# A change to a kernel

A Trainium2 kernel in raw Bass. Each change is traced through the code before it is run; then its result is given, and at the end why.

## The inputs

From the reference program:

~~~python
D_MODEL = 1024
BATCH = 1
SEQ = 256
DEPTH = 2
MEM_LEN = 256
HEAD_DIM = 64
SELF_WIDTH = 3 * D_MODEL // 4
N_MOBA_HEADS = SELF_WIDTH // HEAD_DIM
N_DIFF_HEADS = SELF_WIDTH // (2 * HEAD_DIM)
N_MEM_HEADS = 4
MEM_WIDTH = N_MEM_HEADS * HEAD_DIM
A_IN = 3 * SELF_WIDTH + MEM_WIDTH
B_IN = SELF_WIDTH + MEM_WIDTH
D_FF = 4 * D_MODEL
MOBA_BLOCK = 256
MOBA_TOPK = 3
Q_BLOCK = 128
MOBA_Q_CHUNK = 32
ROPE_THETA = 10000.0
EPS = 1e-6
NEG = -1e30
N_A_LAYERS = DEPTH // 2
N_B_LAYERS = DEPTH - N_A_LAYERS
N_HEADS = 16
HEAD_DIM_2 = D_MODEL // N_HEADS
D_FF_2 = ((8 * D_MODEL // 3 + 127) // 128) * 128
CONV_WIDTH = 3
CHUNK = 64
N_A_LAYERS_2 = DEPTH // 2
N_B_LAYERS_2 = DEPTH - N_A_LAYERS_2
RMS_EPS = 1e-6
FORGET_BIAS = 3.0
_drawn_inputs = setup_inputs
def setup_inputs(seed=0):
    out = dict(first_inputs(seed))
    for name, value in second_inputs(seed + 1).items():
        if name != "x":
            out[name + "_2"] = value
    return out
def setup_inputs(seed=0):
    import zlib
    import numpy as np
    out = dict(_drawn_inputs(seed))
    spreads = {}
    factors = {'a_lambda': 4.633,
     'a_subln': 2.685,
     'a_mem_norm': 8.0,
     'kv_norm': 6.894,
     'b_norm_attn': 8.0,
     'b_mem_norm': 8.0,
     'b_norm_mlp': 3.401,
     'fox_pre_g_2': 2.785}
    for name, (base, spread) in spreads.items():
        noise = np.random.default_rng([zlib.crc32(name.encode()), seed]).standard_normal(out[name].shape)
        drawn = base * np.exp(spread * noise) if base else spread * noise
        out[name] = __import__('jax').numpy.asarray(drawn.astype(out[name].dtype))
    for name, factor in factors.items():
        out[name] = (out[name] * factor).astype(out[name].dtype)
    return out
~~~

## The kernel

This version passes the check below. Parts that the changes do not touch are left out, as marked.

~~~python
import math
from contextlib import ExitStack
import numpy as np
import concourse.bass as bass
from concourse import mybir
P = 128
D = 1024
TOK = 256
KT = D // P
HEAD = 64
SELF_W = 3 * D // 4
MEM_W = D - SELF_W
# ... lines 13 to 29 left out
VALUE_GROUPS = {"in_a": (512, 256), "in_b": (512, 256), "in_sb": (512, 512), "in_fox": (512, 512)}
# ... lines 31 to 37 left out
def stream_plan():
    plan, unit, tile = {}, 0, 0
    for name, tiles, ks in GEMMS:
        body = RING if len(ks) == 1 else 2
        values = sum(VALUE_GROUPS.get(name, ())) // P
# ... lines 43 to 48 left out
    units, first = [], 0
# ... lines 50 to 58 left out
def attention_plan():
    plan, n, t, tiles, plain = {}, 0, 0, 0, 0
# ... lines 61 to 75 left out
def build_program(nc, ins, out):
# ... lines 77 to 82 left out
    with ctx:
        def sb(name, shape, dt=f32):
            return ctx.enter_context(nc.sbuf_tensor(name, shape, dt))
        def sem(name):
            return ctx.enter_context(nc.semaphore(name))
# ... lines 88 to 94 left out
        h2_hi = sb("h2_hi", [P, KT, TOK], f32r)
        h2_lo = sb("h2_lo", [P, KT, TOK], f32r)
        H = sb("H", [P, KT, TOK])
        ZM = sb("ZM", [P, KT, TOK])
        mv_tok = sb("mv_tok", [P, 2, 2, MEM_W])
# ... lines 100 to 104 left out
        ones = sb("ones_sb", [P, TOK])
# ... lines 106 to 122 left out
        sumsq = sb("sumsq", [P, TOK])
# ... lines 124 to 126 left out
        rstd_mem = sb("rstd_mem", [P, TOK])
# ... lines 128 to 131 left out
        with ExitStack() as mlp:
            def mlp_sb(name, shape, dt=f32):
                return mlp.enter_context(nc.sbuf_tensor(name, shape, dt))
# ... lines 135 to 138 left out
        x_tok = ZM[:].rearrange("p k t -> p (k t)").rearrange("p (a f) -> p a f", a=2)
# ... lines 140 to 148 left out
        size_buf = H[:].rearrange("p (b two) t -> p b (two t)", two=2)
# ... lines 150 to 152 left out
        o_hi = sb("o_hi", [P, KT, TOK], f32r)
        o_lo = sb("o_lo", [P, KT, TOK], f32r)
        v_tok = sb("v_tok", [P, 2, D])
        s_buf = sb("s_buf", [P, 4, 2 * TOK])
# ... lines 157 to 162 stand in the diff
        f_p, f_sum = c_buf[:, 1, 0:TOK], c_buf[:, 1, TOK:2 * TOK]
        f_rows = nc.dram_tensor("f_rows", (HEADS2, TOK), f32, kind="Internal").ap()
        bank = [ctx.enter_context(nc.psum_tensor(f"bank{b}", [P, 2 * TOK], f32)) for b in range(8)]
        consts_in = sem("consts_in")
# ... lines 167 to 180 left out
        sq_done = sem("sq_done")
        sum_done = sem("sum_done")
# ... lines 183 to 235 left out
        f_ready = sem("f_ready")
        out_done = sem("out_done")
        xr_done = sem("xr_done")
        xr_out = sem("xr_out")
# ... lines 240 to 245 stand in the diff
        y_rstd = sem("y_rstd")
        x_new = sem("x_new")
        x_squared = sem("x_squared")
        x_mean_ready = sem("x_mean_ready")
        xt_done = sem("xt_done")
        block = ctx.enter_context(nc.Block())
        OPERANDS = {"mem_a": (0, 1), "in_a": (8, 1), "mem_b": (16, 1), "up_a": (24, 1), "in_b": (32, 2),
                    "q_b": (33, 2), "up_b": (48, 1), "in_sb": (56, 1), "up_sb": (64, 1), "in_fox": (72, 2),
                    "q_fox": (73, 2), "up_fox": (88, 1)}
        GAIN_OF = {"mem_a": "a_mem_norm", "mem_b": "b_mem_norm", "in_a": "a_norm_attn", "up_a": "a_norm_mlp",
# ... lines 256 to 258 left out
        NORMS = {n: i for i, n in enumerate(
            ["in_a", "mem_a", "up_a", "in_b", "up_b", "in_sb", "final", "up_sb",
             "in_fox", "up_fox"])}
        MS_AFTER = {"in_a": 3, "up_a": 1, "in_b": 2, "up_b": 1, "in_sb": 3, "up_sb": 1, "in_fox": 3,
# ... lines 263 to 271 left out
        LAST_TILE = {name: plan[name]["tiles"] - plan[name]["values"] - 1 for name in ("in_b", "in_sb")}
# ... lines 273 to 330 left out
            return plan[name]["tiles"] - plan[name]["values"] + (plan["mem_b"]["tiles"] if name == "in_a" else 0)
        def fused(name, tile, step, lags, tail={}):
            tiles, pairs = fused_tiles(name), len(attention_units(name)) // 2
# ... lines 334 to 348 left out
        def _(sp):
            sp.dma_start(gains[:], ins["gains"]).then_inc(gains_in, 16)
            halves = [slice(h * KT // 2, (h + 1) * KT // 2) for h in range(2)]
            def opening():
                w = ins["w_mem_a"]
                sp.dma_start(raw[:, 0, FIRST], w[0, :, FIRST]).then_inc(first_in, 16)
                sp.dma_start(ZM[:, halves[0], :], ins["mem"][:, halves[0], :]).then_inc(mem_in[0], 16)
                sp.dma_start(raw[:, 0, FIRST.stop:], w[0, :, FIRST.stop:]).then_inc(raw_in[0], 16)
                sp.dma_start(ZM[:, halves[1], :], ins["mem"][:, halves[1], :]).then_inc(mem_in[1], 16)
# ... lines 358 to 361 left out
                sp.dma_start(ones[:], ins["ones"]).then_inc(ones_in, 16)
# ... lines 363 to 367 left out
            def rotate(name, j):
# ... lines 369 to 373 left out
                for piece in range(4):
                    src, dst = 32 * (piece ^ 1), 32 * piece
                    sp.dma_start(ROT[dst:dst + 32, at:at + 2, :],
                                 Z[src:src + 32, 2 + 2 * j:4 + 2 * j, :]).then_inc(rot_in[pair % 2], 16)
# ... lines 378 to 437 left out
        def _(pe):
            n_ms, n_vt = [0], [0]
            def values(name):
                g = plan[name]
                token = name in TOKEN_NORMS
                if token:
                    first_rows(name)
                elif name != "in_a":
                    pe.wait_ge(tile_out, g["tile"] - 1)
                for s, (group, _, width, k_tiles) in enumerate(value_units(name)):
                    if name == "in_a" and k_tiles.start == 0:
                        pe.wait_ge(tile_out, 2 * group + 2)
                    if token and group == 1 and k_tiles.start == 0:
                        pe.wait_ge(h_lo, operand_count("q_fox", 0, 0, KT - 1))
                    pe.wait_ge(lo_ready, g["unit"] + s + 1)
                    slot = (g["unit"] + s) % RING
                    for at, k in enumerate(k_tiles):
                        if group == 0:
                            pe.wait_ge(h_hi, operand_count(name, 0, 0, k))
                        w = slice(at * width, (at + 1) * width)
                        ahead = name in ("in_b", "in_sb") and group == 0 and k == 0
                        if ahead:
                            pe.wait_ge(h_lo, operand_count(name, 0, 0, k))
                        for tt in range(2):
                            dst, tokens = bank[2 * group + tt][:, 0:width], slice(tt * P, (tt + 1) * P)
                            if ahead and tt == 1:
                                nc.tensor.matmul(bank[0][:, 0:width], h1_lo[:, k, 0:P], in_turns(w_hi[:, slot, w]),
                                                 start=False, stop=False)
                                pe.wait_ge(tile_out, g["tile"])
                            nc.tensor.matmul(dst, h1_hi[:, k, tokens], in_turns(w_hi[:, slot, w]), start=k == 0, stop=False)
                            nc.tensor.matmul(dst, h1_hi[:, k, tokens], in_turns(w_lo[:, slot, w]), start=False, stop=False)
                        if group == 0:
                            pe.wait_ge(h_lo, operand_count(name, 0, 0, k))
                        for tt in range(1 if ahead else 0, 2):
                            dst, tokens = bank[2 * group + tt][:, 0:width], slice(tt * P, (tt + 1) * P)
                            last = nc.tensor.matmul(dst, h1_lo[:, k, tokens], in_turns(w_hi[:, slot, w]), start=False,
                                                    stop=k == KT - 1)
                        if token and group == 0:
                            next_rows(name, k)
                    last.then_inc(units_done, 1)
                    if s == MS_AFTER[name]:
                        mean_square(columns=True)
                    if name == "in_sb" and s == MS_AFTER[name]:
                        final_mean_square()
                    if name == "in_sb" and s == 6:
                        residual_half(0)
# ... lines 484 to 580 left out
            def out_part(name, s, k_tiles):
                g = plan[name]
                slot, dst = (g["unit"] + s) % RING, bank[OUT_BANK[s]][:, 0:TOK]
                for k in k_tiles:
                    if k == MEMORY_K[0]:
# ... lines 586 to 588 left out
                        else:
                            pe.wait_ge(s_out, heads["diff" if name == "out_a" else "moba"][-1]["n"] + 1)
# ... lines 591 to 601 left out
                for s in range(RING, g["tiles"]):
# ... lines 603 to 611 left out
            def gemm(name, src_hi, src_lo, operand_tile=None):
# ... lines 613 to 644 left out
                def together():
                    units = MS_AFTER[name] + 1
                    first_rows(name)
                    for k in range(KT):
                        pe.wait_ge(h_hi, operand_count(name, 0, 0, k))
                        w = slice(k * P, (k + 1) * P)
                        for s in range(units):
# ... lines 652 to 654 left out
                            dst, slot = bank[s][:, 0:TOK], (g["unit"] + s) % RING
# ... lines 656 to 658 left out
                        for s in range(units):
                            dst, slot = bank[s][:, 0:TOK], (g["unit"] + s) % RING
# ... lines 661 to 665 left out
                    mean_square()
                    pe.wait_ge(lo_ready, g["unit"] + units + 1)
                    pe.wait_ge(tile_out, g["tile"] + units - banks + 1)
                    keep_warm(ones, 1)
# ... lines 670 to 678 left out
            def mean_square(columns=False):
                norm = list(NORMS)[n_ms[0]]
                if norm in TOKEN_NORMS:
                    pe.wait_ge(x_mean_ready, TOKEN_NORMS.index(norm) + 1)
                    pe.wait_ge(rstd_ready, n_ms[0])
                    for tt in range(2):
                        last = nc.tensor.matmul(bank[7][:, tt * P:(tt + 1) * P],
# ... lines 686 to 688 left out
                    n_ms[0] += 1
                    return
                pe.wait_ge(sum_done, KT * (n_ms[0] + 1 + (norm == "in_sb")))
                if n_ms[0]:
# ... lines 693 to 700 stand in the diff
                last.then_inc(ms_done, 1)
                n_ms[0] += 1
            def final_mean_square():
                nc.tensor.matmul(bank[6][:, 0:TOK], ones[:, 0:P], rstd_mem[:], start=True, stop=True).then_inc(ms_done, 1)
                n_ms[0] += 1
            def keep_warm(src, count, at=6):
                for _ in range(count):
                    nc.tensor.matmul(bank[at][:, 0:TOK], src[:, 0:P], src[:], start=True, stop=True)
            def transpose_values(src, first, tiles):
                for j in range(first, first + tiles, 2):
                    if n_vt[0]:
                        pe.wait_ge(vt_out, n_vt[0])
                    for tt in range(2):
                        for jj in range(2):
                            last = nc.tensor.transpose(bank[6][:, tt * TOK + jj * P:tt * TOK + (jj + 1) * P],
                                                       src[:, j + jj, tt * P:(tt + 1) * P], ident[:])
                    last.then_inc(vt_done, 1)
                    n_vt[0] += 1
            def attention(name):
# ... lines 720 to 722 left out
                def operands(u):
                    j = u["j"]
                    if u["mem"]:
                        return (Z[:, j, :], ZM[:, 4 * layer + j, :], mv_tok[:, layer],
# ... lines 727 to 731 left out
                def scores(two):
                    w0, _ = geometry(two[0])
                    q, k, _, ready = operands(two[0])
                    pe.wait_ge(*ready)
                    if two[0]["n"]:
                        pe.wait_ge(s_out, two[0]["n"])
# ... lines 738 to 763 left out
                def outputs(two):
                    emitting = [u for u in two if u["emits"]]
                    diff, mem, v = two[1]["diff"], two[1]["mem"], operands(two[1])[2]
                    pe.wait_ge(t_out, two[1]["t"] + 1)
                    if two[1]["tile"] >= 2:
                        pe.wait_ge(*left_bank(two[1]["tile"] - 2))
# ... lines 770 to 782 left out
                def sub_square(u):
# ... lines 784 to 787 left out
                    nc.tensor.matmul(bank[2][:, j % 2 * TOK:(j % 2 + 1) * TOK], ones[:, 0:P], square[:, j % 2, :],
# ... lines 789 to 811 left out
            gemm("mem_a", a_hi, a_lo)
            values("in_a")
            pe.wait_ge(h_lo, operand_count("mem_b", 0, 0, KT - 1))
            def memory_values():
                pe.wait_ge(consts_in, 16 * len(CONSTS))
                pe.wait_ge(mem_scaled, 4)
# ... lines 818 to 824 stand in the diff
                   (10, 0): lambda: (out_part("out_a", 0, (3,)), out_part("out_a", 1, (3,))),
                   (10, 1): lambda: out_part("out_a", 2, (6, 7, 0))})
            out_tiles("out_a", [(2, (1, 2, 3)), (0, (4,)), (1, (4,)), (2, (4,)), (3, (6, 7, 0, 1)), (0, (5,)),
                                (1, (5,)), (2, (5,)), (3, (2, 3, 4, 5))])
            gemm("up_a", h2_hi, h2_lo)
            gemm("down_a", a_hi, a_lo)
            values("in_b")
            transpose_values(ZM, 6, 2)
            pe.wait_ge(h_lo, operand_count("q_b", 0, 0, KT - 1))
            fused("in_b", lambda s: query_key_tile("in_b", s, *((h1_hi, h1_lo) if s > 2 and s % 2
                                                                else (h2_hi, h2_lo))), attention("in_b"), 2,
# ... lines 836 to 842 left out
            gemm("up_b", h2_hi, h2_lo)
            gemm("down_b", a_hi, a_lo)
            values("in_sb")
# ... lines 846 to 852 left out
            gemm("up_sb", h2_hi, h2_lo)
            token_gemm("down_sb", a_hi, a_lo, gated("up_sb"))
            values("in_fox")
            pe.wait_ge(wf_split, 2)
            for k in range(KT):
                dst = bank[6][:, 0:TOK]
# ... lines 859 to 870 left out
        def run_projection(eng, name, lead, split, before=None, after=None, middle=None, opening=()):
# ... lines 872 to 921 left out
        def _(act):
            steps, n_norm, n_vt, n_columns, early = [0], [0], [0], [0], set()
            def link(instruction):
                steps[0] += 1
                instruction.then_inc(act_step, 1)
                act.wait_ge(act_step, steps[0])
# ... lines 928 to 939 left out
            def squared(norm, src, i, per, k, signal=None):
                n = KT * NORMS[norm] + k
                if n >= 2:
                    act.wait_ge(sum_done, i * per + (n - 1))
                nc.scalar.activation(square[:, k % 2, :], src, ACT.Square).then_inc(sq_done, 1)
            def both_squared(src, root, i, per, k):
                n = KT * NORMS["in_sb"] + k
                act.wait_ge(sum_done, i * per + (n - 1))
                nc.scalar.activation(square[:, 0, :], src, ACT.Square, scale=root).then_inc(sq_done, 1)
                act.wait_ge(sum_done, i * per + n)
                nc.scalar.activation(square[:, 1, :], src, ACT.Square).then_inc(sq_done, 1)
# ... lines 951 to 1030 left out
                for s in range(g["tiles"]):
# ... lines 1032 to 1038 left out
            def relu(name):
                base, first_tile = PRODUCTS[name], plan[name]["tile"]
                def tile(i, done, b, first):
                    act.wait_ge(tile_out, i * 4 + (first_tile + b + 1))
                    nc.scalar.activation(a_hi[:, i * 4 + b, :], u_buf[:, b, :], ACT.Square).then_inc(a_hi_ready, 1)
# ... lines 1044 to 1073 left out
            def norm_scale(columns=False):
                act.wait_ge(ms_done, n_norm[0] + 1)
                token = list(NORMS)[n_norm[0]] in TOKEN_NORMS
                scale = 1.0 if token else 1.0 / D
                eps = joint_eps if n_norm[0] == NORMS["in_sb"] else eps_col[:]
                dst = rstd_mem if n_norm[0] in (NORMS["mem_a"], NORMS["final"]) else rstd
                src = bank[6 if n_norm[0] == NORMS["final"] else 7][:, 0:TOK]
                if columns:
                    act.wait_ge(v_out, VALUE_PIECES * n_columns[0])
                    n_columns[0] += 1
                    link(nc.scalar.activation(log_ms_col[:], x_mean if token else bank[7][:, TOK:TOK + 2], ACT.Ln,
                                              scale=scale, bias=eps))
                    nc.scalar.activation(rstd_col[:], log_ms_col[:], ACT.Exp, scale=-0.5).then_inc(col_ready, 1)
                if n_norm[0] == NORMS["final"]:
                    act.wait_ge(rstd_ready, n_norm[0])
                link(nc.scalar.activation(log_ms[:], src, ACT.Ln, scale=scale, bias=eps))
# ... lines 1090 to 1099 left out
            def gate_high():
                act.wait_ge(wf_in, 16)
                nc.scalar.copy(wf_hi[:],
                               H[:, 0:KT // 2, :].rearrange("p a (b c) -> p (a b) c", c=P)).then_inc(wf_split, 1)
# ... lines 1104 to 1112 stand in the diff
                for s, (group, first, width, k_tiles) in enumerate(units):
                    split(0, RING, g["unit"] + s + RING, KT)
                    if s == MS_AFTER[name]:
                        norm_scale(columns=True)
                    if name == "in_sb" and s == MS_AFTER[name]:
# ... lines 1118 to 1125 stand in the diff
                        act.wait_ge(units_done, g["unit"] + s + 1)
                        act.wait_ge(col_ready, n_columns[0])
                        for tt in range(2):
# ... lines 1129 to 1136 stand in the diff
            def query_key_tile(name, s):
                g = plan[name]
                split(0, RING, g["unit"] + g["values"] + s + RING, KT)
            def residual_half(half):
                act.wait_ge(xr_done, half + 1)
                for tt in range(2):
                    nc.scalar.copy(x_tok[:, tt, half * TOKEN_WIDTH:(half + 1) * TOKEN_WIDTH],
                                   bank[4 + tt][:]).then_inc(xr_out, 1)
            def copy_values(dst, first, tiles):
                for j in range(0, tiles, 2):
                    act.wait_ge(vt_done, n_vt[0] + 1)
                    nc.scalar.copy(dst[:, :, (first + j) * P:(first + j + 2) * P],
                                   bank[6][:].rearrange("p (t c) -> p t c", t=2)).then_inc(vt_out, 1)
                    n_vt[0] += 1
            def attention(name):
                pair, ahead = pair_of(name), AHEAD[name]
                stick = name == "in_sb"
                def exps(u):
# ... lines 1155 to 1157 left out
                    if stick:
                        nb = size_buf[:, n % 4, 0:whole]
                        link(nc.scalar.activation(nb, s_buf[:, n % 4, 0:whole], ACT.Abs))
                        link(nc.scalar.activation(nb, nb, ACT.Exp, scale=-1.0))
# ... lines 1162 to 1164 left out
                    for qt in range(2):
                        cols = slice(0, w0) if qt == 0 else slice(w0, whole)
                        last = nc.scalar.activation(p_buf[:, n % 4, cols], s_buf[:, n % 4, cols], ACT.Exp,
# ... lines 1168 to 1190 left out
                def out_hi(u):
                    j = u["j"]
                    act.wait_ge(o_done, u["t"] + 1)
                    src = bank[(7, 3)[u["tile"] % 2]][:, 0:TOK]
                    if u["diff"]:
                        nc.scalar.copy(H[:, j, :], src).then_inc(sub_copied, 1)
                        if j >= 2:
                            act.wait_ge(sub_ms, j - 1)
                        nc.scalar.activation(square[:, j % 2, :], src, ACT.Square).then_inc(sub_out, 1)
                    else:
                        nc.scalar.copy(o_hi[:, output_feature_tile(u), :], src).then_inc(o_hi_out, 1)
# ... lines 1202 to 1242 left out
            for k in range(4):
                high("mem_a", ZM, a_hi, 0, 0, k)
# ... lines 1245 to 1247 left out
            for k in range(4, KT):
                high("mem_a", ZM, a_hi, 0, 0, k)
# ... lines 1250 to 1255 left out
            for k in range(4):
                high("in_a", X, h1_hi, 0, 0, k)
            act.wait_ge(x_in[1], 16)
            for k in (4, 5):
                high("in_a", X, h1_hi, 0, 0, k)
            split(0, RING, RING, KT)
            for k in (6, 7):
                high("in_a", X, h1_hi, 0, 0, k)
            act.wait_ge(a_ready, RING)
            for u in range(1, RING):
                for k in (2 * u - 2, 2 * u - 1):
                    squared("in_a", X[:, k, :], 0, 0, k)
# ... lines 1268 to 1278 stand in the diff
            values("in_b")
            copy_values(mv_tok[:, 1], 0, 2)
            fused("in_b", lambda s: query_key_tile("in_b", s), attention("in_b"), 2)
            out_projection("out_b", "up_b")
            project("up_b", after=relu("up_b"), middle=norm_scale)
# ... lines 1284 to 1286 left out
            values("in_sb")
            fused("in_sb", lambda s: query_key_tile("in_sb", s), attention("in_sb"), 3,
                  {(0, 0): lambda: residual_half(1),
                   (10, 1): lambda: split_early(plan["out_sb"]["unit"] + RING)})
            token_stage("out_sb")
            new_operands(0, [("up_sb", h2_hi)])
            project("up_sb", after=conv_gelu("up_sb"), middle=(norm_scale, load_gelu))
            token_stage("down_sb", {0: lambda: conv_high("up_sb", plan["up_sb"]["trips"], 0), 1: load_exp})
            new_operands(1, [("in_fox", h1_hi), ("q_fox", h2_hi)])
            values("in_fox")
            act.wait_ge(f_abs, 1)
            link(nc.scalar.activation(f_n, f_n, ACT.Exp))
# ... lines 1299 to 1303 left out
            new_operands(2, [("up_fox", h2_hi)])
            project("up_fox", after=conv_gelu("up_fox"), middle=(norm_scale, load_gelu))
            token_stage("down_fox", {0: lambda: conv_high("up_fox", plan["up_fox"]["trips"], 0), 1: load_exp})
        @block.vector
        def _(dve):
            steps, early = [0], set()
            def link(instruction):
                steps[0] += 1
                instruction.then_inc(dve_step, 1)
                dve.wait_ge(dve_step, steps[0])
# ... lines 1314 to 1321 left out
            def split_early(name, ahead=RING - 1):
                unit = plan[name]["unit"] + ahead
                split(0, RING, unit, KT)
                early.add(unit)
            def evict(name, s):
                g = plan[name]
                unit = g["unit"] + g["values"] + s
                dve.wait_ge(units_done, unit + 1)
                dve.wait_ge(rstd_ready, NORMS[name] + 1)
                dst, scale = (Z[:, s, :] if s < 16 else None), rstd
                memory = s - (g["tiles"] - g["values"])
                if memory >= 0:
                    dst, scale = ZM[:, 4 + memory, :], rstd_mem
                nc.vector.tensor_tensor(halves_of(dst), product(s % 2), halves_of(scale[:]),
                                        ALU.mult).then_inc(tile_out, 1)
            def query_key_tile(name, s):
# ... lines 1338 to 1340 left out
                if (name, s) != ("in_sb", LAST_TILE["in_sb"]):
                    split(0, RING, g["unit"] + g["values"] + s + RING - 1, KT)
            def values(name, behind={}):
                g = plan[name]
                for s in range(len(value_units(name))):
                    split(0, RING, g["unit"] + s + RING - 1, KT)
                    if s in behind:
                        behind[s]()
# ... lines 1349 to 1353 left out
                dve.wait_ge(first_hi, u + 1)
                nc.vector.tensor_tensor(w_lo[:, u, FIRST], raw[:, u, FIRST], w_hi[:, u, FIRST].bitcast(f32),
                                        ALU.subtract).then_inc(first_lo, 1)
            def second_half(u):
# ... lines 1358 to 1363 stand in the diff
                dve.wait_ge(sum_done, 2 * KT)
                for u in range(RING):
                    nc.vector.tensor_tensor(ZM[:, u, :], Z[:, 8 + u, :], rstd_mem[:],
                                            ALU.mult).then_inc(mem_scaled, 1)
# ... lines 1368 to 1370 left out
            def low(name, src, dst_hi, dst_lo, i, per, k):
                at = i * per + k
                dve.wait_ge(h_hi, operand_count(name, i, per, k))
                nc.vector.scalar_tensor_tensor(dst_lo[:, at, :], src[:, at, :], gain(GAIN_OF[name], at),
                                               dst_hi[:, at, :].bitcast(f32), ALU.mult,
                                               ALU.subtract).then_inc(h_lo, 1)
            def residual(name, operands, behind=None):
                per = plan[name]["body"]
                def tile(i, done, b, first):
                    dve.wait_ge(units_done, done)
                    x = halves_of(X[:, i * per + b, :])
                    nc.vector.tensor_tensor(x, product(b), x, ALU.add).then_inc(tile_out, 1)
                    for operand, hi, lo in operands:
                        low(operand, X, hi, lo, i, per, b)
# ... lines 1385 to 1387 left out
            def out_projection(name, operand):
                g = plan[name]
                for s in range(g["tiles"]):
                    dve.wait_ge(units_done, g["unit"] + s + 1)
                    x = halves_of(X[:, s, :])
                    nc.vector.tensor_tensor(x, product(OUT_BANK[s % RING]), x, ALU.add).then_inc(tile_out, 1)
                    if s < g["tiles"] - 1:
                        split(0, RING, g["unit"] + s + RING - 1, KT)
                    if s:
                        low(operand, X, h2_hi, h2_lo, 0, 0, s - 1)
                low(operand, X, h2_hi, h2_lo, 0, 0, g["tiles"] - 1)
                split(0, RING, g["unit"] + g["tiles"] + RING - 2, KT)
# ... lines 1400 to 1404 left out
            def relu(name):
                base = PRODUCTS[name]
                def before(i, done, b, first):
                    dve.wait_ge(units_done, done)
                    dve.wait_ge(rstd_ready, NORMS[name] + 1)
# ... lines 1410 to 1418 left out
            def conv_taps(name):
                tap0, first_tile = FIRST_TAP[name], plan[name]["tile"]
                layer = 0 if name == "up_sb" else 1
                def before(i, done, b, first):
                    dve.wait_ge(units_done, done)
                    dve.wait_ge(rstd_ready, NORMS[name] + 1)
# ... lines 1425 to 1429 left out
                def after(i, done, b, first):
                    dve.wait_ge(tap2_ready, i * 4 + (tap0 + b + 1))
                    dve.wait_ge(tile_out, i * 4 + (first_tile + b + 1))
                    nc.vector.scalar_tensor_tensor(c_buf2[:, b, 1:TOK], u_buf[:, b % 2, 0:TOK - 1],
                                                   conv[:, layer, 1, bass.ds(i * 4 + b, 1)],
                                                   c_buf2[:, b, 1:TOK], ALU.mult, ALU.add).then_inc(tap1_ready, 1)
# ... lines 1436 to 1448 left out
            def final_rows(tiles):
                dve.wait_ge(rstd_ready, NORMS["final"] + 1)
# ... lines 1451 to 1453 left out
            def token_stage(name, operands=(), entry=()):
# ... lines 1455 to 1464 left out
                def update(tt, first, width):
                    part = slice(first, first + width)
                    dve.wait_ge(y_rstd, 2 * t + tt + 1)
                    nc.vector.scalar_tensor_tensor(x_tok[:, tt, part], y_tok[:, tt, part], y_scale[:, tt:tt + 1],
                                                   x_tok[:, tt, part], ALU.mult, ALU.add).then_inc(x_new, 1)
# ... lines 1470 to 1475 left out
                def first_part(tt):
                    dve.wait_ge(y_squared, 4 * t + SQUARED[name][0, tt])
                    nc.vector.tensor_scalar(y_first[:, tt:tt + 1], y_part[:, 0, tt:tt + 1], EPS, None,
                                            ALU.add).then_inc(y_first_ready, 1)
# ... lines 1480 to 1532 left out
                nc.vector.tensor_tensor(x_mean, x_part[:, 0, :], x_part[:, 1, :], ALU.add).then_inc(x_mean_ready, 1)
            def attention(name):
# ... lines 1535 to 1540 left out
                def masked(u):
# ... lines 1542 to 1555 left out
                    if stick:
                        if n - u["first"] >= 4:
                            dve.wait_ge(arg_ready, n - u["first"] - 3)
                        nc.vector.scalar_tensor_tensor(s_buf[:, n % 4, 0:whole], b[:, 0:whole], SCALE, mask_ex[:],
                                                       ALU.mult, ALU.add).then_inc(s_out, 1)
# ... lines 1561 to 1586 left out
                def log_weights(u):
# ... lines 1588 to 1598 left out
                    if n - u["first"] >= SUMMED:
                        dve.wait_ge(scanned, n - u["first"] + 1)
                        dve.wait_ge(arg_ready, n - u["first"])
                        nc.vector.tensor_tensor(c, c, z, ALU.add).then_inc(arg_ready, 1)
# ... lines 1603 to 1612 left out
                def rotated(j):
# ... lines 1614 to 1620 left out
                    nc.vector.tensor_tensor(Z[:, 2 + 2 * j:4 + 2 * j, :], turned, rot, ALU.add).then_inc(roped, 1)
# ... lines 1622 to 1657 left out
            for k in range(4):
                low("mem_a", ZM, a_hi, a_lo, 0, 0, k)
            second_half(0)
            for k in range(4, KT):
                low("mem_a", ZM, a_hi, a_lo, 0, 0, k)
# ... lines 1663 to 1667 left out
            for k in range(4):
                low("in_a", X, h1_hi, h1_lo, 0, 0, k)
            take_memory(1)
            for k in (4, 5):
                low("in_a", X, h1_hi, h1_lo, 0, 0, k)
            split(0, RING, RING, KT)
            for k in (6, 7):
                low("in_a", X, h1_hi, h1_lo, 0, 0, k)
# ... lines 1676 to 1682 stand in the diff
            for pair in range(2):
                last = nc.vector.tensor_tensor(lam_prod[:, pair, :], lam_in[:, 2 * pair, :],
                                               lam_in[:, 2 * pair + 1, :], ALU.mult)
            link(last)
            nc.vector.tensor_reduce(lam_sum[:], lam_prod[:], AX.X, ALU.add).then_inc(lam_ready, 1)
            dve.wait_ge(lam_ready, 2)
            link(nc.vector.tensor_tensor(neg_lam[:], lam_exp[:, 1:2], lam_exp[:, 0:1], ALU.subtract))
# ... lines 1690 to 1696 stand in the diff
            values("in_b")
            fused("in_b", lambda s: query_key_tile("in_b", s), attention("in_b"), 2,
                  {(9, 0): lambda: split_early("out_b")})
            out_projection("out_b", "up_b")
# ... lines 1701 to 1703 left out
            values("in_sb", {4: lambda: final_rows(range(0, 3)), 5: lambda: final_rows(range(3, 6)),
                             6: lambda: final_rows(range(6, KT))})
            fused("in_sb", lambda s: query_key_tile("in_sb", s), attention("in_sb"), 3,
                  {(8, 0): lambda: split(0, RING, plan["out_sb"]["unit"] + RING - 2, KT),
                   (10, 0): lambda: split_early("out_sb"), (11, 0): lambda: split_early("out_sb", RING)})
            token_stage("out_sb", [("up_sb", h2_hi, h2_lo)])
            project("up_sb", *conv_taps("up_sb"))
            token_stage("down_sb", [("in_fox", h1_hi, h1_lo), ("q_fox", h2_hi, h2_lo)],
                        {0: lambda: conv_low("up_sb", plan["up_sb"]["trips"], 0)})
            values("in_fox")
            dve.wait_ge(f_logits, 1)
            dve.wait_ge(rstd_ready, NORMS["in_fox"] + 1)
            link(nc.vector.tensor_tensor(halves_of(f_x), product(6), halves_of(rstd[:]), ALU.mult))
            link(nc.vector.tensor_scalar(f_x, f_x, b_f[:], -1.0, ALU.add, ALU.mult))
            nc.vector.scalar_tensor_tensor(f_n, f_x, -1.0, f_x, ALU.mult, ALU.min).then_inc(f_abs, 1)
            dve.wait_ge(f_log, 1)
            link(nc.vector.scalar_tensor_tensor(f_p, f_x, 0.0, f_n, ALU.max, ALU.add))
            link(nc.vector.tensor_tensor_scan(f_sum, ones[:], f_p, 0.0, ALU.mult, ALU.add))
            nc.vector.tensor_scalar(f_x, f_sum, 1.0 / SCALE, None, ALU.mult).then_inc(f_cum, 1)
            fused("in_fox", lambda s: query_key_tile("in_fox", s), attention("in_fox"), 2)
            token_stage("out_fox", [("up_fox", h2_hi, h2_lo)])
# ... lines 1725 to 1727 left out
        def _(pool):
            steps, n_odd = [0], [0]
            def link(instruction):
                steps[0] += 1
                instruction.then_inc(pool_step, 1)
                pool.wait_ge(pool_step, steps[0])
            def sum_squares(norm):
                n, total = NORMS[norm], rstd_mem if norm == "mem_a" else sumsq
                if n > 1:
                    pool.wait_ge(ms_done, n)
                link(nc.gpsimd.memset(total[:], 0.0))
                def add(i, b, first):
                    pool.wait_ge(sq_done, i * 2 + (KT * n + b + 1))
                    if n or not first:
                        pool.wait_ge(sum_done, i * 2 + (KT * n + b))
                    nc.gpsimd.tensor_tensor(total[:], total[:], square[:, b, :], ALU.add).then_inc(sum_done, 1)
                add(0, 0, True)
                add(0, 1, False)
                with pool.Fori(1, KT // 2 - 1) as i:
                    add(i, 0, False)
# ... lines 1748 to 1753 stand in the diff
                nc.gpsimd.memset(sumsq[:], 0.0)
                link(nc.gpsimd.memset(rstd_mem[:], 0.0))
                with pool.Fori(0, KT) as i:
                    for b, total in enumerate((sumsq, rstd_mem)):
                        pool.wait_ge(sq_done, i * 2 + (KT * n + b + 1))
                        pool.wait_ge(sum_done, i * 2 + (KT * n + b))
                        nc.gpsimd.tensor_tensor(total[:], total[:], square[:, b, :], ALU.add).then_inc(sum_done, 1)
            def rope(layer):
                for j in range(ROPE_PAIRS):
                    pair = ROPE_PAIRS * layer + j
                    z = Z[:, 2 + 2 * j:4 + 2 * j, :]
                    pool.wait_ge(tile_out, plan[("in_a", "in_b")[layer]]["tile"] + 2 * j + 4)
# ... lines 1766 to 1769 left out
            def stick_weights():
                for u in heads["stick"][:SUMMED]:
# ... lines 1772 to 1775 left out
                    nc.gpsimd.tensor_tensor(c, c, s_buf[:, n % 4, 0:whole], ALU.add).then_inc(arg_ready, 1)
            def forget_masks():
                for u in heads["forget"]:
# ... lines 1779 to 1781 left out
                    nc.gpsimd.tensor_tensor(kept[:, 2:4, :], kept[:, 0:2, :],
                                            mask_in[:, 0:P].unsqueeze(1).broadcast_to([P, 2, P]),
                                            ALU.add).then_inc(f_ready, 1)
# ... lines 1785 to 1792 left out
            def conv_products(name):
                base, tap0 = PRODUCTS[name], FIRST_TAP[name]
                def trip(i):
                    for b in range(4):
# ... lines 1797 to 1800 left out
                        nc.gpsimd.tensor_tensor(c, c, m_buf[:, b % 2, 0:TOK - 2], ALU.add).then_inc(taps_done, 1)
                        if b % 2:
                            pool.wait_ge(taps_done, i * 4 + (tap0 + b + 1))
                            pool.wait_ge(gelu_ready, i * 2 + (pair - PRODUCTS["up_sb"] + 1))
                            pool.wait_ge(a_ready, i * 2 + (pair + RING - 1))
                            nc.gpsimd.tensor_tensor(prod[:, b // 2, :], gate[:, b // 2, :], c_buf2[:, b, :],
                                                    ALU.mult).then_inc(prod_ready, 1)
# ... lines 1808 to 1814 stand in the diff
            relu("up_a")
            sum_squares("in_b")
            rope(1)
            sum_squares("up_b")
# ... lines 1819 to 1830 left out
def in_units(name, v, q, k, q_mem=None):
    values = [np.concatenate([read_in_turns(v[P * kt:P * (kt + 1), first:first + width]) for kt in k_tiles],
# ... lines 1833 to 1836 left out
    return np.concatenate(values + ([] if q_mem is None else [tiles_of(q_mem)]) + [pairs])
def feature_major(t):
    return np.ascontiguousarray(t.T.reshape(KT, P, TOK).transpose(1, 0, 2))
def shape_constants():
# ... lines 1841 to 1848 left out
    return {"ones": np.ones((P, TOK), np.float32),
# ... lines 1850 to 1906 left out
~~~

## The check

Each version is built for the chip and then run in the instruction-level simulator with its race detector on. The run must end, and the outputs must be finite and agree with the reference within bounds. A version can fail by a data race, a semaphore race, a deadlock, NaN or inf, wrong values, a read of memory that it has not written, or a refusal by the build. The simulator fills memory that was never written with NaN and refuses most reads of bytes that still belong to an earlier tile.

## Change 1, to the kernel above

~~~diff
--- before.py
+++ after.py
@@ -157,6 +157,7 @@
         n_buf = sb("n_buf", [P, 2, 2 * TOK])
         c_buf = sb("c_buf", [P, 2, 2 * TOK])
         p_buf = sb("p_buf", [P, 4, 2 * TOK])
+        mem_square = s_buf[:].rearrange("p b (two t) -> p (b two) t", two=2)
         sub_rms = n_buf[:, :, 0:TOK]
         pt_buf = sb("pt_buf", [P, 2, 2 * TOK])
         f_x, f_n = c_buf[:, 0, 0:TOK], c_buf[:, 0, TOK:2 * TOK]
@@ -240,6 +241,7 @@
         gain_in = sem("gain_in")
         gain_squared = sem("gain_squared")
         gain_joined = sem("gain_joined")
+        mem_added = sem("mem_added")
         y_half = sem("y_half")
         y_squared = sem("y_squared")
         y_first_ready = sem("y_first_ready")
@@ -693,8 +695,13 @@
                     pe.wait_ge(rstd_ready, n_ms[0])
                 else:
                     pe.wait_ge(ones_in, 16)
-                src = rstd_mem if norm == "mem_a" else sumsq
-                last = nc.tensor.matmul(bank[7][:, 0:TOK], ones[:, 0:P], src[:], start=True, stop=True)
+                if norm == "mem_a":
+                    pe.wait_ge(mem_added, 1)
+                    nc.tensor.matmul(bank[7][:, 0:TOK], ones[:, 0:P], rstd_mem[:], start=True, stop=False)
+                    last = nc.tensor.matmul(bank[7][:, 0:TOK], ones[:, 0:P], mem_square[:, KT // 2, :], start=False,
+                                            stop=True)
+                else:
+                    last = nc.tensor.matmul(bank[7][:, 0:TOK], ones[:, 0:P], sumsq[:], start=True, stop=True)
                 for tt in range(2 if columns else 0):
                     last = nc.tensor.matmul(bank[7][:, TOK + tt:TOK + tt + 1], sumsq[:, tt * P:(tt + 1) * P],
                                             ones[:, 0:1], start=True, stop=True)
@@ -818,7 +825,7 @@
                 transpose_values(ZM, 2, 2)
             fused("in_a", lambda s: query_key_tile("in_a", s, *((h1_hi, h1_lo) if s < 2 + 2 * ROPE_PAIRS
                                                                 else (h2_hi, h2_lo))), attention("in_a"), 2,
-                  {(0, 1): mean_square, (1, 0): memory_values,
+                  {(0, 0): mean_square, (1, 0): memory_values,
                    (9, 0): lambda: out_part("out_a", 0, (6, 7, 0, 1)),
                    (9, 1): lambda: out_part("out_a", 1, (6, 7, 0, 1)),
                    (9, 2): lambda: (out_part("out_a", 0, (2,)), out_part("out_a", 1, (2,))),
@@ -1104,9 +1111,9 @@
             def memory_operand(s):
                 for k in range(4 * s, 4 * s + 4):
                     high("mem_b", ZM, h2_hi, 0, 0, k)
-            def memory_squares(first):
-                for k in (first, first + 1):
-                    squared("mem_a", ZM[:, k, :], 0, 0, k)
+            def memory_squares(tiles):
+                for k in tiles:
+                    nc.scalar.activation(mem_square[:, k, :], ZM[:, k, :], ACT.Square).then_inc(sq_done, 1)
             def values(name, middle=None):
                 g = plan[name]
                 units = value_units(name)
@@ -1118,8 +1125,8 @@
                         norm_scale()
                     if name == "in_a" and s < 2:
                         memory_operand(s)
-                    if name == "in_a" and s in (2, 4, 5):
-                        memory_squares((0, None, 4, 6)[s - 2])
+                    if name == "in_a" and s == 2:
+                        memory_squares(range(KT // 2, KT))
                     if name == "in_sb" and s == 7:
                         residual_half(0)
                     if k_tiles.stop == KT:
@@ -1129,8 +1136,6 @@
                             nc.scalar.activation(v_tok[:, tt, first:first + width],
                                                  bank[2 * group + tt][:, 0:width], ACT.Identity,
                                                  scale=rstd_col[:, tt:tt + 1]).then_inc(v_out, 1)
-                    if name == "in_a" and s == 3:
-                        memory_squares(2)
             def split_early(unit):
                 split(0, RING, unit, KT)
                 early.add(unit)
@@ -1268,11 +1273,12 @@
                 split(0, RING, RING + u, KT)
             for k in (6, 7):
                 squared("in_a", X[:, k, :], 0, 0, k)
+            memory_squares(range(KT // 2))
             values("in_a")
             act.wait_ge(lam_ready, 1)
             nc.scalar.activation(lam_exp[:], lam_sum[:], ACT.Exp).then_inc(lam_ready, 1)
             fused("in_a", lambda s: query_key_tile("in_a", s), attention("in_a"), 3,
-                  {(0, 1): norm_scale, (1, 1): lambda: copy_values(mv_tok[:, 0], 0, 2)})
+                  {(0, 0): norm_scale, (1, 1): lambda: copy_values(mv_tok[:, 0], 0, 2)})
             out_projection("out_a", "up_a")
             project("up_a", after=relu("up_a"), middle=norm_scale)
             project("down_a", before=stream_tile("down_a", [("in_b", h1_hi), ("q_b", h2_hi)], "in_b"))
@@ -1358,6 +1364,12 @@
                 dve.wait_ge(hi_ready, u + 1)
                 nc.vector.tensor_tensor(w_lo[:, u, FIRST.stop:], raw[:, u, FIRST.stop:],
                                         w_hi[:, u, FIRST.stop:].bitcast(f32), ALU.subtract).then_inc(lo_ready, 1)
+            def memory_sums():
+                total = mem_square[:, KT // 2, :]
+                dve.wait_ge(sq_done, KT * NORMS["mem_a"] + KT)
+                for k in range(KT // 2 + 1, KT - 1):
+                    link(nc.vector.tensor_tensor(total, total, mem_square[:, k, :], ALU.add))
+                nc.vector.tensor_tensor(total, total, mem_square[:, KT - 1, :], ALU.add).then_inc(mem_added, 1)
             def scale_memory():
                 dve.wait_ge(rstd_ready, NORMS["mem_a"] + 1)
                 dve.wait_ge(h_lo, operand_count("mem_b", 0, 0, KT - 1))
@@ -1676,7 +1688,7 @@
             for u in (2, 3):
                 take_memory(u)
                 split(0, RING, RING - 1 + u, KT)
-            values("in_a", {1: lambda: [low("mem_b", ZM, h2_hi, h2_lo, 0, 0, k) for k in range(KT)]})
+            values("in_a", {1: lambda: [low("mem_b", ZM, h2_hi, h2_lo, 0, 0, k) for k in range(KT)], 3: memory_sums})
             dve.wait_ge(tile_out, RING)
             dve.wait_ge(consts_in, 16 * len(CONSTS))
             nc.vector.tensor_scalar(subln_s[:], subln[:], 1.0 - LAM_INIT, None, ALU.mult)
@@ -1690,7 +1702,7 @@
             nc.vector.tensor_scalar(neg_lam[:], neg_lam[:], -LAM_INIT, None, ALU.add).then_inc(lam_ready, 1)
             dve.wait_ge(lam_ready, 3)
             fused("in_a", lambda s: query_key_tile("in_a", s), attention("in_a"), 3,
-                  {(0, 1): scale_memory, (10, 1): lambda: split_early("out_a")})
+                  {(0, 0): scale_memory, (10, 1): lambda: split_early("out_a")})
             out_projection("out_a", "up_a")
             project("up_a", *relu("up_a"))
             project("down_a", before=residual("down_a", [("in_b", h1_hi, h1_lo), ("q_b", h2_hi, h2_lo)]))
@@ -1748,6 +1760,15 @@
                     add(i, 1, False)
                 add(KT // 2 - 1, 0, False)
                 add(KT // 2 - 1, 1, False)
+            def memory_sums():
+                n = KT * NORMS["mem_a"]
+                pool.wait_ge(sq_done, n + 2)
+                link(nc.gpsimd.tensor_tensor(rstd_mem[:], mem_square[:, 0, :], mem_square[:, 1, :], ALU.add))
+                pool.wait_ge(sq_done, n + 3)
+                link(nc.gpsimd.tensor_tensor(rstd_mem[:], rstd_mem[:], mem_square[:, 2, :], ALU.add))
+                pool.wait_ge(sq_done, n + 4)
+                nc.gpsimd.tensor_tensor(rstd_mem[:], rstd_mem[:], mem_square[:, 3, :],
+                                        ALU.add).then_inc(sum_done, KT)
             def sum_both():
                 n = NORMS["in_sb"]
                 pool.wait_ge(ms_done, n)
@@ -1808,7 +1829,7 @@
                 with pool.Fori(0, plan[name]["trips"]) as i:
                     trip(i)
             sum_squares("in_a")
-            sum_squares("mem_a")
+            memory_sums()
             pool.wait_ge(consts_in, 16 * len(CONSTS))
             rope(0)
             sum_squares("up_a")
~~~

### Trace

1. Hunks in order.
- `mem_square`: a view of `s_buf` [P,4,512] as [P,8,256].
- `mem_added`: a new semaphore.
- PE `mean_square`: for `mem_a`, two accumulating matmuls into `bank[7][:, 0:TOK]`, from `rstd_mem` and `mem_square[:, 4]`.
- PE, ACT and DVE `fused("in_a")`: `mean_square`, `norm_scale` and `scale_memory` move from (0,1) to (0,0).
- ACT `memory_squares`: writes `mem_square` instead of `square`; tiles 0..3 before `values`, tiles 4..7 at s == 2; the calls at s = 3, 4, 5 go.
- DVE `memory_sums`: at s == 3, folds tiles 4..7 into tile 4.
- Pool `memory_sums`: folds tiles 0..3 into `rstd_mem`, then `sum_done` += 8. It replaces `sum_squares("mem_a")`.

2. Shape of the view. One `s_buf` slot of 512 columns gives two tiles of 256, so tiles 0,1 are slot 0, tiles 2,3 slot 1, tiles 4,5 slot 2, tiles 6,7 slot 3. The split stays in the free dimension, and `p` remains dim 0, as the Trainium skill on SBUF requires. No bytes are added.

3. `sq_done`. `NORMS["in_a"]` is 0 and `NORMS["mem_a"]` is 1. ACT issues the eight `in_a` squares (1..8), then tiles 0..3 (9..12), then tiles 4..7 (13..16). Pool waits for 10 before reading tiles 0 and 1, 11 before tile 2, 12 before tile 3. DVE waits for 16 before tiles 4..7. All increments come from ACT, whose queue the Trainium skill (PSUM page) calls strict FIFO, so each value names one square. The next norm, `up_a`, starts from 16 as before.

4. Are the sources of the squares present? `high("mem_a", ZM, ...)` for k 0..7 precedes both calls on ACT, so ZM was waited for and read there already. ZM tiles 0..3 are next overwritten by `scale_memory`, after `rstd_ready` 2. That comes from ACT's second `norm_scale`, later in ACT order than every square. That closes the read of ZM tiles 0..3.

5. Pool arithmetic. The first instruction writes `rstd_mem` from tiles 0 and 1, so the old memset is not needed. `link` waits on `pool_step` before tile 2, again before tile 3. The last add increments `sum_done`. All operands are fp32 in SBUF, legal for Pool. After 8 from `in_a`, `sum_done` becomes 16.

6. Does the jump 8 to 16 upset a waiter? PE for `in_a` waits for 8, and for `mem_a` 8*(1+1) = 16. `scale_memory` waits `2 * KT` = 16. Pool in `sum_squares("up_a")` waits 16 + b: 16 at b = 0, 17 after its own add. ACT `squared("up_a")` waits n-1 = 15 at k = 0, 16 at k = 1, 17 at k = 2. All remain reachable. Could the +8 meet PE's wait for 8 before the last `in_a` add finished? Two linked Pool instructions stand between them on a strict FIFO queue; their completions have been waited for, so the earlier add is complete.

7. Is an increment of 8 on a compute instruction legal? The overview page of the Trainium skill says compute semaphores increment by 1, against 16 for DMAs. Every printed compute increment elsewhere is 1. Whether the builder turns away `then_inc(sum_done, KT)` is not shown by any printed line. The rule may describe the usual convention rather than an encoding limit, and this remains an open risk of refusal.

8. DVE arithmetic. The loop `range(5, 7)` adds tiles 5 and 6, each through `link`; then tile 7 is added and `mem_added` becomes 1. Tile 4 is the starting total, so 4+5+6+7 is complete. Together with Pool's 0+1+2+3 no tile is missed or counted twice. Each in-place total is read only after the previous link, which covers the same-engine hazard of the VectorE page.

9. PE. It waits `sum_done` 16, `rstd_ready` 1 and `mem_added` 1. Then start=True, stop=False with `rstd_mem`, and start=False, stop=True with tile 4, on the same bank and columns, back to back. The second adds where the first set the bits, so the result is the ones-product of both halves. Operands are fp32 like `ones`. The old contents of bank 7, with the column values at TOK, are read by ACT's first `norm_scale`; `rstd_ready` 1 follows the linked read. `last` carries `ms_done`. For `mem_a`, `columns` is False, so `last` is the second matmul.

10. Deadlock in `values("in_a")`. Widths 512 and 256 give four units plus two, s = 0..5, and RING is 4. ACT at s = 2 splits unit g+6, needing PE to finish unit g+2, whose low part DVE made before `values`. Squares 4..7 follow with no wait. DVE at s = 3 splits g+6, then waits `sq_done` 16, which ACT reaches without needing DVE again. PE at s = 3 needs `lo_ready` g+4, supplied by DVE at s = 0, and `sum_done` 8 from Pool. ACT `norm_scale(columns=True)` needs `ms_done` 1. No cycle.

11. Deadlock at (0,0). Lines 334 to 348 of `fused` are left out, but keys like (0, 0) are already used by `in_sb` on ACT. PE's `mean_square` depends on Pool, DVE's `values`, and `rstd_ready` 1, all earlier. ACT's `norm_scale` needs `ms_done` 2; DVE's `scale_memory` needs `rstd_ready` 2. If PE runs tile 0 first, its unit is g+6, already split; tile 1 is g+7 and DVE's last split in `values` is g+8. ACT's split for tile 0 needs only that tile done. PE's (0,0) work never waits on DVE's (0,0) work. `memory_values` at (1,0) still follows `mem_scaled` 4.

12. Is `s_buf` reused too soon? DVE's score writes go to slot n % 4. Slots 0,1 were read by Pool: `scale_memory` waits `sum_done` 16. Slots 2,3 were read by DVE itself and slot 2 by PE: `rstd_ready` 2 follows `ms_done` 2, which follows the matmul. With `scale_memory` at the first step, every attention write follows. `square` loses its `mem_a` turns; the diff heads write it on ACT after `ms_done` 1, which implies `sum_done` 8, so Pool's `in_a` reads are over.

13. Does `s_buf` share bytes with something live at the start? The `mlp` ExitStack closes before `o_hi`, so `s_buf` may lie over an MLP buffer. `o_hi`, `o_lo` and `v_tok` take 8 KiB each before it. If `a_hi` (32 tiles of 1 KiB) heads that region, `s_buf` starts at least 24 KiB into it, while `gemm("mem_a")` uses tiles 0..7. Lines 135 to 138 and any overlay order are left out, so this is supported but not proven.

14. `rstd_mem` hand-over: Pool writes, PE reads after `sum_done` 16, ACT overwrites after `ms_done` 2, DVE reads after `rstd_ready` 2. `sum_squares("up_a")` waits `ms_done` 2 and uses `sumsq`. Clean.

15. Weighing. No printed line gives a fault. The riskiest new access is the early use of `s_buf`; its reuse closes at `dve.wait_ge(sum_done, 2 * KT)` with `rstd_ready` 2. The leftovers are the increment of 8 (refusal) and the unseen overlay (race), neither established. The forecast is a pass.

Verdict before the run: it passes the check (chance of passing: 82 in 100).

### Result

The version passed the check. It also gave the right result on a Trainium2 chip.

## Why change 1 passed

A near version failed with a semaphore race:

~~~text
SemaphoreRace: DVE (I-9686) increments semaphore 121:sum_done from 12 to 16 and is not ordered after Pool (I-12324)'s wait for it >= 7, which can be met by Pool (I-12321) (incremented it to 7) and also by this update: on hardware the wait may pass after either.
~~~

From that version to this one:

~~~diff
--- before.py
+++ after.py
@@ -242,4 +242,5 @@
         gain_squared = sem("gain_squared")
         gain_joined = sem("gain_joined")
+        mem_added = sem("mem_added")
         y_half = sem("y_half")
         y_squared = sem("y_squared")
@@ -696,4 +697,5 @@
                     pe.wait_ge(ones_in, 16)
                 if norm == "mem_a":
+                    pe.wait_ge(mem_added, 1)
                     nc.tensor.matmul(bank[7][:, 0:TOK], ones[:, 0:P], rstd_mem[:], start=True, stop=False)
                     last = nc.tensor.matmul(bank[7][:, 0:TOK], ones[:, 0:P], mem_square[:, KT // 2, :], start=False,
@@ -1368,5 +1370,5 @@
                 for k in range(KT // 2 + 1, KT - 1):
                     link(nc.vector.tensor_tensor(total, total, mem_square[:, k, :], ALU.add))
-                nc.vector.tensor_tensor(total, total, mem_square[:, KT - 1, :], ALU.add).then_inc(sum_done, KT // 2)
+                nc.vector.tensor_tensor(total, total, mem_square[:, KT - 1, :], ALU.add).then_inc(mem_added, 1)
             def scale_memory():
                 dve.wait_ge(rstd_ready, NORMS["mem_a"] + 1)
@@ -1767,5 +1769,5 @@
                 pool.wait_ge(sq_done, n + 4)
                 nc.gpsimd.tensor_tensor(rstd_mem[:], rstd_mem[:], mem_square[:, 3, :],
-                                        ALU.add).then_inc(sum_done, KT // 2)
+                                        ALU.add).then_inc(sum_done, KT)
             def sum_both():
                 n = NORMS["in_sb"]
~~~

The easiest place to break is the count in `sum_done`. Pool's `sum_squares("in_a")` chains its adds on it. Before the eighth add it waits for 7, which the seventh add should supply.

ACT does not wait for that add. `squared` for the eighth tile waits only for `n - 1`, which is 6. It then issues the memory squares, with no `sum_done` wait inside `memory_squares`. DVE waits only for `sq_done` 16, so nothing printed orders its last add after Pool's wait for 7 or after the seventh add.

In the near version that add ended in `.then_inc(sum_done, KT // 2)`. With `sum_done` at 6 it would give 10 and release Pool's wait early. The message names exactly this: a DVE increment, seen as 12 to 16, unordered after Pool's wait for 7. The deciding rule comes from the message: a wait must not be open to an increment from elsewhere that is ordered neither after the wait nor after the increments it counted.

Here DVE signals `mem_added` and PE adds `pe.wait_ge(mem_added, 1)`. The printed increments of `sum_done` are all Pool's. Its +8 follows two linked adds, after every `in_a` wait on Pool, so 16 again means that Pool's part is finished. DVE's part has its own count, and PE needs both before its pair of matmuls.

The trace in hindsight. The forecast was right. Steps 6, 8 and 9 decided it: Pool's +8 comes after linked adds, DVE raises `mem_added`, and PE waits for both.

Step 6 tested the jump against PE's wait for 8 and the `up_a` waits, but not against Pool's own `in_a` wait for 7, where the near version failed. It never states why DVE needs a separate semaphore.

Step 7's doubt is settled: an increment of 8 builds and ran correctly on the chip. Step 13's overlay doubt is settled for the check, which found no race; its `a_hi` layout was a guess. Steps 10 and 11 rested on left-out lines for RING and the order inside `fused`, and step 12 also relied on that order.

To carry over. When part of a sum moves to a second engine, check every wait on the shared counter, including the first engine's own chain waits from the preceding sum. If the new increment is ordered neither after one of them nor after the increments that wait counts, and is large enough to meet it in place of one of those, that wait can be met by the wrong update.
